# Attention scores moved from full fp32 matmuls to split fp32r operands: new high and low tiles for queries and keys, their handshakes, and later zeroing of the scan buffers

A Trainium2 kernel in raw Bass, reviewed for correctness before it was run.

## The reference

~~~python
import jax, jax.numpy as jnp
from jax import lax
import numpy as np
D_MODEL = 1024
BATCH = 1
SEQ = 512
DEPTH = 1
GRID_W = 64
HEAD_DIM = 64
ATTN_HEADS = 8
ATTN_KV_HEADS = 2
ATTN_GROUP = ATTN_HEADS // ATTN_KV_HEADS
ROPE_THETA = 10000.0
Q_BLOCK = 128
HGRN_HEADS = 8
HGRN_KEY_DIM = 64
HGRN_VAL_DIM = 64
HGRN_CHUNK = 32
ATTN_WIDTH = ATTN_HEADS * HEAD_DIM
KV_WIDTH = ATTN_KV_HEADS * HEAD_DIM
HGRN_KW = HGRN_HEADS * HGRN_KEY_DIM
HGRN_VW = HGRN_HEADS * HGRN_VAL_DIM
D_FF = 2816
NORM_EPS = 1e-6
IN_SPLITS = (ATTN_WIDTH, KV_WIDTH, KV_WIDTH, HGRN_KW, HGRN_KW, HGRN_KW, HGRN_VW, HGRN_VW, D_MODEL, D_MODEL)
IN_WIDTH = 3 * KV_WIDTH + ATTN_WIDTH - KV_WIDTH + 3 * HGRN_KW + 2 * HGRN_VW + 2 * D_MODEL
kernel_name = "hybrid_gqa_axial_hgrn2_macaron"
def rmsnorm(x, g):
    x32 = x.astype(jnp.float32)
    y = x32 * lax.rsqrt(jnp.mean(x32 * x32, axis=-1, keepdims=True) + NORM_EPS)
    return (y * g.astype(jnp.float32)).astype(x.dtype)
def swiglu(h, w_gate, w_up, w_down):
    return (jax.nn.silu(h @ w_gate) * (h @ w_up)) @ w_down
def split_columns(p):
    offsets = [int(o) for o in np.cumsum(IN_SPLITS)[:-1]]
    return jnp.split(p, offsets, axis=-1)
def axial_rope_tables(seq_len):
    rows = seq_len // GRID_W
    row = jnp.repeat(jnp.arange(rows, dtype=jnp.float32), GRID_W)
    col = jnp.tile(jnp.arange(GRID_W, dtype=jnp.float32), rows)
    n_freq = HEAD_DIM // 4
    inv = ROPE_THETA ** (-jnp.arange(n_freq, dtype=jnp.float32) / n_freq)
    ang = jnp.concatenate([row[:, None] * inv, col[:, None] * inv], axis=-1)
    return jnp.cos(ang), jnp.sin(ang)
def apply_rope(x, cos, sin):
    x32 = x.astype(jnp.float32)
    x1, x2 = jnp.split(x32, 2, axis=-1)
    c = cos[:, None, :]
    s = sin[:, None, :]
    return jnp.concatenate([x1 * c - x2 * s, x2 * c + x1 * s], axis=-1).astype(x.dtype)
def axial_gqa_attention(q, k, v, q_g, k_g, cos, sin):
    B, S, _ = q.shape
    q = apply_rope(rmsnorm(q.reshape(B, S, ATTN_HEADS, HEAD_DIM), q_g), cos, sin)
    k = apply_rope(rmsnorm(k.reshape(B, S, ATTN_KV_HEADS, HEAD_DIM), k_g), cos, sin)
    v = v.reshape(B, S, ATTN_KV_HEADS, HEAD_DIM)
    q = (q * (HEAD_DIM ** -0.5)).reshape(B, S // Q_BLOCK, Q_BLOCK, ATTN_KV_HEADS, ATTN_GROUP, HEAD_DIM)
    q_blocks = jnp.moveaxis(q, 1, 0)
    def attend(qb):
        s = jnp.einsum('bqgrd,bkgd->bgrqk', qb, k).astype(jnp.float32)
        p = jax.nn.softmax(s, axis=-1).astype(v.dtype)
        return jnp.einsum('bgrqk,bkgd->bqgrd', p, v)
    o = lax.map(attend, q_blocks)
    return jnp.moveaxis(o, 0, 1).reshape(B, S, ATTN_WIDTH)
def gated_scan_chunked(q, k, v, log_f):
    B, H, S, Dk = q.shape
    Dv = v.shape[-1]
    C = HGRN_CHUNK
    N = S // C
    q, k, v, log_f = [t.astype(jnp.float32).reshape(B, H, N, C, t.shape[-1]) for t in (q, k, v, log_f)]
    b = jnp.cumsum(log_f, axis=3)
    b_mid = b[:, :, :, C // 2 - 1:C // 2, :]
    b_last = b[:, :, :, C - 1:, :]
    scores = jnp.einsum('bhntd,bhnsd->bhnts', q * jnp.exp(b - b_mid), k * jnp.exp(b_mid - b))
    lower = jnp.tril(jnp.ones((C, C), dtype=bool))
    scores = jnp.where(lower, scores, 0.0)
    o_intra = jnp.einsum('bhnts,bhnse->bhnte', scores, v)
    contrib = jnp.einsum('bhnsd,bhnse->bhnde', k * jnp.exp(b_last - b), v)
    decay = jnp.exp(b_last[:, :, :, 0, :])
    def step(state, inp):
        dec, add = inp
        return dec[..., None] * state + add, state
    _, states_in = lax.scan(step, jnp.zeros((B, H, Dk, Dv), jnp.float32),
                            (jnp.moveaxis(decay, 2, 0), jnp.moveaxis(contrib, 2, 0)))
    states_in = jnp.moveaxis(states_in, 0, 2)
    o_inter = jnp.einsum('bhntd,bhnde->bhnte', q * jnp.exp(b), states_in)
    return (o_intra + o_inter).reshape(B, H, S, Dv)
def hgrn2_bidirectional(q, f_fwd, f_bwd, i, g, lb, norm_g):
    B, S, _ = q.shape
    def heads(t, d):
        return t.reshape(B, S, HGRN_HEADS, d).transpose(0, 2, 1, 3)
    qh = heads(jax.nn.silu(q), HGRN_KEY_DIM)
    vh = heads(i, HGRN_VAL_DIM)
    def direction(f_logits, lb_dir, reverse):
        f = lb_dir + (1.0 - lb_dir) * jax.nn.sigmoid(f_logits.astype(jnp.float32))
        kh = heads(1.0 - f, HGRN_KEY_DIM)
        lfh = heads(jnp.log(f), HGRN_KEY_DIM)
        ts = (qh, kh, vh, lfh)
        if reverse:
            ts = tuple(jnp.flip(t, axis=2) for t in ts)
        o = gated_scan_chunked(*ts)
        return jnp.flip(o, axis=2) if reverse else o
    o = direction(f_fwd, lb[0], False) + direction(f_bwd, lb[1], True)
    o = rmsnorm(o.transpose(0, 2, 1, 3), norm_g.reshape(HGRN_HEADS, HGRN_VAL_DIM))
    o = o.reshape(B, S, HGRN_VW) * jax.nn.silu(g.astype(jnp.float32))
    return o.astype(g.dtype)
def setup_inputs(seed: int = 0) -> dict:
    key = jax.random.key(seed)
    ks = jax.random.split(key, 20)
    f32 = jnp.float32
    def w(k, shape, fan_in):
        return jax.random.normal(k, shape, f32) * (fan_in ** -0.5)
    def gain(k, shape):
        return 1.0 + 0.02 * jax.random.normal(k, shape, f32)
    return {
        "x": jax.random.normal(ks[0], (BATCH, SEQ, D_MODEL), f32),
        "ffn1_norm_g": gain(ks[1], (DEPTH, D_MODEL)),
        "ffn1_w_gate": w(ks[2], (DEPTH, D_MODEL, D_FF), D_MODEL),
        "ffn1_w_up": w(ks[3], (DEPTH, D_MODEL, D_FF), D_MODEL),
        "ffn1_w_down": w(ks[4], (DEPTH, D_FF, D_MODEL), D_FF),
        "mix_norm_g": gain(ks[5], (DEPTH, D_MODEL)),
        "w_in": w(ks[6], (DEPTH, D_MODEL, IN_WIDTH), D_MODEL),
        "q_norm_g": gain(ks[7], (DEPTH, HEAD_DIM)),
        "k_norm_g": gain(ks[8], (DEPTH, HEAD_DIM)),
        "hgrn_lb_logits": 0.1 * jax.random.normal(ks[9], (2, DEPTH + 1, HGRN_KW), f32),
        "hgrn_out_norm_g": gain(ks[10], (DEPTH, HGRN_VW)),
        "w_branch_attn": w(ks[11], (DEPTH, ATTN_WIDTH, D_MODEL), ATTN_WIDTH),
        "w_branch_hgrn": w(ks[12], (DEPTH, HGRN_VW, D_MODEL), HGRN_VW),
        "w_out": w(ks[13], (DEPTH, D_MODEL, D_MODEL), D_MODEL),
        "ffn2_norm_g": gain(ks[14], (DEPTH, D_MODEL)),
        "ffn2_w_gate": w(ks[15], (DEPTH, D_MODEL, D_FF), D_MODEL),
        "ffn2_w_up": w(ks[16], (DEPTH, D_MODEL, D_FF), D_MODEL),
        "ffn2_w_down": w(ks[17], (DEPTH, D_FF, D_MODEL), D_FF),
        "final_norm_g": gain(ks[18], (D_MODEL,)),
    }
def reference(x, ffn1_norm_g, ffn1_w_gate, ffn1_w_up, ffn1_w_down, mix_norm_g, w_in,
              q_norm_g, k_norm_g, hgrn_lb_logits, hgrn_out_norm_g, w_branch_attn,
              w_branch_hgrn, w_out, ffn2_norm_g, ffn2_w_gate, ffn2_w_up, ffn2_w_down,
              final_norm_g):
    S = x.shape[1]
    cos, sin = axial_rope_tables(S)
    lb_all = jnp.cumsum(jax.nn.softmax(hgrn_lb_logits.astype(jnp.float32), axis=1), axis=1)
    for l in range(DEPTH):
        x = x + 0.5 * swiglu(rmsnorm(x, ffn1_norm_g[l]), ffn1_w_gate[l], ffn1_w_up[l], ffn1_w_down[l])
        h = rmsnorm(x, mix_norm_g[l])
        aq, ak, av, hq, hff, hfb, hi, hg, ga, gb = split_columns(h @ w_in[l])
        y_attn = axial_gqa_attention(aq, ak, av, q_norm_g[l], k_norm_g[l], cos, sin) @ w_branch_attn[l]
        y_hgrn = hgrn2_bidirectional(hq, hff, hfb, hi, hg, lb_all[:, l, :], hgrn_out_norm_g[l]) @ w_branch_hgrn[l]
        merged = jax.nn.sigmoid(ga) * y_attn + jax.nn.sigmoid(gb) * y_hgrn
        x = x + merged @ w_out[l]
        x = x + 0.5 * swiglu(rmsnorm(x, ffn2_norm_g[l]), ffn2_w_gate[l], ffn2_w_up[l], ffn2_w_down[l])
    return rmsnorm(x, final_norm_g)
_drawn_inputs = setup_inputs
def setup_inputs(seed=0):
    import zlib
    import numpy as np
    out = dict(_drawn_inputs(seed))
    spreads = {}
    factors = {'ffn1_norm_g': 5.869,
     'mix_norm_g': 5.759,
     'q_norm_g': 8.0,
     'k_norm_g': 8.0,
     'hgrn_lb_logits': 8.0,
     'hgrn_out_norm_g': 8.0,
     'ffn2_norm_g': 7.548,
     'final_norm_g': 2.91}
    for name, (base, spread) in spreads.items():
        noise = np.random.default_rng([zlib.crc32(name.encode()), seed]).standard_normal(out[name].shape)
        drawn = base * np.exp(spread * noise) if base else spread * noise
        out[name] = __import__('jax').numpy.asarray(drawn.astype(out[name].dtype))
    for name, factor in factors.items():
        out[name] = (out[name] * factor).astype(out[name].dtype)
    return out
~~~

## The kernel before

This version passed the check below.

Parts that the change does not touch are left out, as marked.

~~~python
from contextlib import ExitStack
import numpy as np
import concourse.bass as bass
from concourse import mybir
F32 = mybir.dt.float32
F32R = mybir.dt.float32r
I32 = mybir.dt.int32
U32 = mybir.dt.uint32
ALU = mybir.AluOpType
ACT = mybir.ActivationFunctionType
AX = mybir.AxisListType
P = 128
D, S, FF = 1024, 512, 2816
HD = 64
NH, NKV = 8, 2
HH = 8
CHUNK = 32
SUPER = 2 * CHUNK
NSUP = S // SUPER
EPS = 1e-6
ROOT_D = D ** -0.5
KT = D // P
FT = FF // P
ST = S // P
UW = KT * P
DW = FT // 2 * P
RAW_SLOTS, W_SLOTS, AHEAD = 2, 4, 3
PAIRS = HH // 2
LINE = 256
STREAMS = [("up1", 2 * FT, UW), ("down1", 2 * KT, DW), ("proj", 26, UW), ("gates", 2 * KT, UW),
           ("branch", KT, UW),
           ("wout", KT, UW), ("up2", 2 * FT, UW), ("down2", FT, UW)]
BASE, WIDTH = {}, []
for _name, _count, _width in STREAMS:
    BASE[_name] = len(WIDTH)
    WIDTH += [_width] * _count
UNITS = len(WIDTH)
PROJ = ([("av", 0), ("ak", 0)] + [("aq", t) for t in range(4)] + [("hi", t) for t in range(4)]
        + [("hf", h) for h in range(4)] + [("hq", t) for t in range(4)]
        + [("hf", h) for h in range(4, HH)] + [("hg", t) for t in range(4)])
V_TILES = {i: w for w, i in enumerate(i for i, (kind, _) in enumerate(PROJ) if kind in ("av", "hi"))}
FIRST_ITEM = 9
GATES_ATTN, GATES_SILU, GATES_TILE = [0, 1], [2, 3, 4], [[5], [6], [7], [8], [9], [10, 11], [12], [13]]
GATE_PLACES = ([("x", n) for n in range(6)] + [("hq", 0), ("spare", 0), ("hgate", 0), ("hq", 1), ("hq", 2), ("hgate", 1),
               ("k_in0", 0), ("hq", 3), ("hgate", 2), ("k_in1", 0)])
GATES_LAST = [14, 15]
TILES = 2 * PAIRS
SCRATCH = 2048
ITEMS = 4 * ST
MIX_CONSTS = [("cos", S), ("sin", S), ("keep", S), ("mask", 2 * P), ("head_mean", P)]
MIX_COLS = sum(w for _, w in MIX_CONSTS)
def build(nc, xT_in, up1, down1, proj, gates, branch, wout, up2, down2, mix_const, small_const, gains, gain_row, lb_logits, x_spill, out):
    with ExitStack() as ctx:
        def sb(name, shape, dt=F32):
            return ctx.enter_context(nc.sbuf_tensor(name, shape, dt))
        def sem(name):
            return ctx.enter_context(nc.semaphore(name))
        small = sb("small", [P, 2 * P])
# ... lines 59 to 79 left out
        REGION = 110 * 1024
# ... lines 81 to 97 left out
        hq, hgate = at("hq", 32, [P, 4, S]), at("hgate", 40, [P, 4, S])
        v_h = at("v_h", 48, [P, ST, S])
        consts = at("consts", 56, [P, MIX_COLS])
        c = {}
        col = 0
        for name, width in MIX_CONSTS:
            c[name] = consts[:, col:col + width]
            col += width
        qk = at("qk", 64, [P, 5, S])
        v_a = at("v_a", 74, [P, ST, P])
        prob = at("prob", 76, [P, 2, S])
        prob_t = at("prob_t", 80, [P, 2, ST, P])
        q_cos = prob
        q_swap = [at("q_swap0", 16, [P, S]), at("q_swap1", 18, [P, S])]
        v_tmp = at("v_tmp", 85, [P, S])
        q_sq, q_ms, q_rs, q_t = (at(n, 87 + 2 * i, [P, S]) for i, n in enumerate(("q_sq", "q_ms", "q_rs", "q_t")))
        silu_tmp = [q_sq, q_ms, q_rs, q_t]
        k_in = [at("k_in0", 64, [P, S]), sq_sum]
        b_cum = [at("b_cum0", 66, [P, S]), at("b_cum1", 68, [P, S])]
        q_pad = [at("q_pad0", 78, [P, 7, S])[:, 0:7:6, :], xT[:, 6:8, :]]
        k_sc = [at("k_sc0", 70, [P, S]), at("k_sc1", 72, [P, S])]
        q_sc, k_end = at("q_sc", 74, [P, S]), at("k_end", 76, [P, S])
        k_nat = [at("k_nat0", 80, [P, ST, P]), at("k_nat1", 88, [P, ST, P])]
        kq_far = at("kq_far", 82, [P, NSUP, 2, CHUNK])
        state = [at("state0", 84, [P, HD, NSUP]), at("state1", 86, [P, HD, NSUP])]
        sc_m = [at("sc_m0", 96, [P, 2, S]), at("sc_m1", 100, [P, 2, S])]
        decay = [at("decay0", 104, [P, S])[:], at("decay1", 106, [P, S])[:]]
        spare = at("spare", 108, [P, 1, S])
        o_ms, o_rs = at("o_ms", 92, [P, S]), at("o_rs", 94, [P, S])
        o_t = at("o_t", 56, [P, S])
        o_u = at("o_u", 58, [P, S])
# ... lines 129 to 132 left out
        ps = ctx.enter_context(nc.psum_tensor("ps", [P, 8, S], F32))
        UP_BANKS, RES_BANKS, MEAN_BANK, Y_BANKS = (0, 2), 4, 6, (6, 7)
        XT_BANKS, TOK_BANKS = (4, 5, 7), (4, 0)
        raw_loaded = [sem(f"raw_loaded{i}") for i in range(RAW_SLOTS)]
        x_loaded = [sem(f"x_loaded{n}") for n in range(KT)]
        const_loaded, small_loaded, mix_loaded = sem("const_loaded"), sem("small_loaded"), sem("mix_loaded")
        hi_done, lo_done, unit_done = sem("hi_done"), sem("lo_done"), sem("unit_done")
        x_done, sq_done, sum_done = sem("x_done"), sem("sq_done"), sem("sum_done")
        hh_done, h_done, mean_done = sem("hh_done"), sem("h_done"), sem("mean_done")
        rv_done, rln_done, ry_done, rs_done = sem("rv_done"), sem("rln_done"), sem("ry_done"), sem("rs_done")
        gate_read, up_read, sig_done = sem("gate_read"), sem("up_read"), sem("sig_done")
        prod_done, act_done, ghi_done, glo_done = sem("prod_done"), sem("act_done"), sem("ghi_done"), sem("glo_done")
        dve_seq, act_seq, pool_seq = sem("dve_seq"), sem("act_seq"), sem("pool_seq")
        lb_loaded, lb_exp, lb_ready = sem("lb_loaded"), sem("lb_exp"), sem("lb_ready")
        proj_read = sem("proj_read")
        vt_done, vn_done = sem("vt_done"), sem("vn_done")
        qsq_done, qms_done, qeps_done, qr_done = sem("qsq_done"), sem("qms_done"), sem("qeps_done"), sem("qr_done")
        cos_done = sem("cos_done")
        qn_done, rope_done = sem("qn_done"), sem("rope_done")
        qswap_done = [sem(f"qswap_done{i}") for i in range(2)]
        s_done, nm_done, p_done, pt_done = sem("s_done"), sem("nm_done"), sem("p_done"), sem("pt_done")
        pta_done, ptb_done, pv_done = sem("pta_done"), sem("ptb_done"), sem("pv_done")
        inv_done, pn_done, yahi_done, yalo_done = sem("inv_done"), sem("pn_done"), sem("yahi_done"), sem("yalo_done")
        fs_done, sl_done, sil_done = sem("fs_done"), sem("sl_done"), sem("sil_done")
        k_done, lf_done, b_done = sem("k_done"), sem("lf_done"), sem("b_done")
        d1_done, d3_done = sem("d1_done"), sem("d3_done")
        fd_done, fac_done, kfar_done, qfar_done = sem("fd_done"), sem("fac_done"), sem("kfar_done"), sem("qfar_done")
        e5_done = sem("e5_done")
        e1_done, e2_done, e3_done, e4_done = sem("e1_done"), sem("e2_done"), sem("e3_done"), sem("e4_done")
        qs_done, ks_done, ke_done, qe_done = sem("qs_done"), sem("ks_done"), sem("ke_done"), sem("qe_done")
        sc_done, scm_done, kt_done, kn_done = sem("sc_done"), sem("scm_done"), sem("kt_done"), sem("kn_done")
        zero_done, con_done, state_done = sem("zero_done"), sem("con_done"), sem("state_done")
        o_done, osq_done, oms_done = sem("o_done"), sem("osq_done"), sem("oms_done")
        ocp_done, pad_zeroed = sem("ocp_done"), sem("pad_zeroed")
# ... lines 167 to 177 left out
        FIRST_UNITS, PARTS, PART, WARM, WARM_BANK = 2, 4, UW // 4, 11, 7
        PART_BEHIND = [1, 3, 4]
        RAW_CREDIT, W_CREDIT, BANK_CREDIT = RAW_SLOTS, W_SLOTS, 2
# ... lines 181 to 184 left out
        def _(sp):
# ... lines 186 to 206 left out
            for name, count, width in STREAMS:
                if name == "proj":
                    for i in range(count):
                        if 8 <= i <= 12:
                            m = i - 8
                            sp.wait_ge(qn_done, m + 1)
                            if m >= 2:
                                sp.wait_ge(rope_done, m - 1)
                            for at_row in range(0, P, 32):
                                sp.dma_start(q_swap[m % 2][at_row:at_row + 32, :],
                                             qk[at_row ^ 32:(at_row ^ 32) + 32, m, :]).then_inc(qswap_done[m % 2], 16)
                        sp.wait_ge(lo_done, BASE[name] + i + 1)
                        sp.dma_start(raw[:, i % 2, 0:width], proj[i, :, :]).then_inc(raw_loaded[i % 2], 16)
# ... lines 220 to 230 left out
                sp.dma_start(out[t, :, S:D], x_tok[:, t, S:D]).then_inc(out_stored, 16)
            sp.wait_ge(out_stored, 16 * 2 * ST)
        @block.gpsimd
        def _(pool):
            nc.gpsimd.memset(g_lo[:, 0, :].bitcast(F32), 0.0).then_inc(warm_ready, 1)
            def accumulate(first, a):
                pool.wait_ge(sq_done, a + 1)
                if first:
                    nc.gpsimd.tensor_copy(sq_sum[:], sq[:]).then_inc(sum_done, 1)
                else:
                    pool.wait_ge(sum_done, a)
                    nc.gpsimd.tensor_tensor(sq_sum[:], sq_sum[:], sq[:], ALU.add).then_inc(sum_done, 1)
            pool.wait_ge(mean_done, 1)
            for n in range(KT):
                accumulate(n == 0, 8 + n)
            for d in range(2):
                nc.gpsimd.memset(decay[d], 0.0).then_inc(zero_done, 1)
            for masked in sc_m:
                nc.gpsimd.memset(masked[:], 0.0).then_inc(zero_done, 1)
            pool.wait_ge(mix_loaded, 16)
            for m in range(5):
                pool.wait_ge(qn_done, m + 1)
                if m >= 2:
                    pool.wait_ge(rope_done, m - 1)
                nc.gpsimd.tensor_tensor(q_cos[:, m % 2, :], qk[:, m, :], c["cos"], ALU.mult).then_inc(cos_done, 1)
            supers = lambda t: t.rearrange("p (n c) -> p n c", c=SUPER)
            def to_end(u):
                pool.wait_ge(b_done, u + 1)
                b3 = supers(b_cum[u % 2][:])
                if u >= 2:
                    pool.wait_ge(kfar_done, u - 1)
                upper, lower = (b3[:, :, 16:33:16], b3[:, :, 32:49:16]) if u % 2 else (b3[:, :, 31:48:16], b3[:, :, 15:32:16])
                nc.gpsimd.tensor_tensor(fac[:, u % 2, :, :], upper, lower, ALU.subtract).then_inc(fd_done, 1)
                if u == 0:
                    pool.wait_ge(pt_done, 2 * ITEMS)
                else:
                    pool.wait_ge(kt_done, u)
                end = b3[:, :, 0 if u % 2 else SUPER - 1]
                nc.gpsimd.tensor_tensor(supers(k_end[:]), end.unsqueeze(2).to_broadcast([P, NSUP, SUPER]), b3,
                                        ALU.subtract).then_inc(d3_done, 1)
            def query(u):
                pool.wait_ge(e1_done, u + 1)
                pool.wait_ge(sil_done, u // 2 + 1)
                nc.gpsimd.tensor_tensor(q_sc[:], q_sc[:], hq[:, u // 2, :], ALU.mult).then_inc(qs_done, 1)
                pool.wait_ge(qs_done, u + 1)
                pool.wait_ge(fac_done, u + 1)
                late = 1 - u % 2
                nc.gpsimd.tensor_tensor(kq_far[:, :, late, :], supers(q_sc[:])[:, :, CHUNK * late:CHUNK * (late + 1)],
                                        fac[:, u % 2, :, late].unsqueeze(2).to_broadcast([P, NSUP, CHUNK]), ALU.mult).then_inc(qfar_done, 1)
            def key_to_end(u):
                pool.wait_ge(e3_done, u + 1)
                pool.wait_ge(k_done, u + 1)
                nc.gpsimd.tensor_tensor(k_end[:], k_end[:], k_in[u % 2][:], ALU.mult).then_inc(ke_done, 1)
            def gate_outputs(t):
                pool.wait_ge(osq_done, t + 1)
                pool.wait_ge(sil_done, HH)
                nc.gpsimd.tensor_tensor(o_t[:], o_t[:], hgate[:, t, :], ALU.mult).then_inc(og_done, 1)
            pool.wait_ge(spilled, 16)
            nc.gpsimd.memset(q_pad[1], 0.0).then_inc(pad_zeroed, 1)
            pool.wait_ge(sil_done, HH)
            pool.wait_ge(pt_done, 2 * ITEMS)
            nc.gpsimd.memset(q_pad[0], 0.0).then_inc(pad_zeroed, 1)
            to_end(0)
            query(0)
            key_to_end(0)
            pool.wait_ge(sil_done, HH)
            pool.wait_ge(pv_done, ITEMS)
            for masked in k_nat:
                nc.gpsimd.memset(masked[:], 0.0).then_inc(zero_done, 1)
            to_end(1)
            for u in range(TILES - 1):
# ... lines 302 to 307 left out
            gate_outputs(PAIRS - 1)
            pool.wait_ge(mean_done, 2)
            for n in range(KT):
                accumulate(n == 0, 16 + n)
            pool.wait_ge(grow_loaded, 16)
            for t in range(ST):
                pool.wait_ge(tsq_done, t + 1)
                nc.gpsimd.tensor_tensor(x_tok[:, t, 0:S], x_tok[:, t, 0:S], out_gain[:, 0:S], ALU.mult).then_inc(tgain_done, 1)
        @block.scalar
        def _(act):
            A = nc.scalar.activation
# ... lines 319 to 326 left out
            def split_hi(cst, it=0, width=None):
# ... lines 328 to 332 left out
                act.wait_ge(unit_done, cst + 1 + 4 * it)
                A(w_hi[:, cst % 4, 0:width], raw[:, cst % 2, 0:width], ACT.Copy).then_inc(hi_done, 1)
            def x_tile(r, it, q, split):
                n = 2 * it + q
# ... lines 337 to 343 left out
            def x_to_tokens(groups):
                for g in groups:
                    act.wait_ge(xt_done, g + 1)
                    A(x_tok[:, g // 2, S * (g % 2):S * (g % 2 + 1)], ps[:, XT_BANKS[g % 3], :], ACT.Copy).then_inc(xtok_done, 1)
            def down_tokens():
                base = BASE["down2"]
# ... lines 350 to 357 left out
                for t in range(ST):
# ... lines 359 to 368 left out
                    act.wait_ge(tgain_done, t + 1)
                    A(x_tok[:, t, 0:S], x_tok[:, t, 0:S], ACT.Copy, scale=tok_y[:, t:t + 1]).then_inc(out_act, 1)
                act.wait_ge(out_act, ST)
                act.dma_start(out[ST - 1, :, 0:S], x_tok[:, ST - 1, 0:S]).then_inc(out_stored, 16)
            def rms_estimate(m):
                act.wait_ge(mean_done, m + 1)
                A(sq[:], ps[:, MEAN_BANK, :], ACT.Copy, scale=1.0 / D, bias=EPS).then_inc(rv_done, 1)
                act.wait_ge(rv_done, m + 1)
                A(rs[:], sq[:], ACT.Ln).then_inc(rln_done, 1)
                act.wait_ge(rln_done, m + 1)
                A(rs[:], rs[:], ACT.Exp, scale=-0.5).then_inc(ry_done, 1)
            def ffn(k):
                base, f0 = BASE[f"up{k}"], FT * (k - 1)
                def up_body(it, first=False, groups=()):
                    for q in range(2):
                        if q:
# ... lines 385 to 393 left out
                        act.wait_ge(act_done, f + 1)
                        A(g_hi[:, 2 * it + q, :], un[:], ACT.Copy).then_inc(ghi_done, 1)
                if k == 1:
                    up_body(0, True)
# ... lines 398 to 420 left out
            def first_parts(h):
                part = slice(PART * h, PART * (h + 1))
                for i in range(FIRST_UNITS):
                    act.wait_ge(raw_loaded[i] if h == PARTS - 1 else part_loaded[h][i], 16)
                    A(w_hi[:, i, part], raw[:, i, part], ACT.Copy).then_inc(first_hi, 1)
            first_parts(0)
            act.wait_ge(const_loaded, 16)
            for n in range(KT):
                act.wait_ge(x_loaded[n], 16)
                A(h_hi[:, n, :], xT[:, n, :], ACT.Copy, scale=gain[:, n:n + 1]).then_inc(hh_done, 1)
                if n in PART_BEHIND:
                    first_parts(PART_BEHIND.index(n) + 1)
            for n in range(KT):
                if n >= 3:
                    act.wait_ge(sum_done, n - 1)
                A((sq, un)[n % 2][:] if n else sq_sum[:], xT[:, n, :], ACT.Square).then_inc(sq_done, 1)
                if n == 2:
                    split_hi(2)
            ffn(1)
            def prob_t_copy(q):
                act.wait_ge(pt_done, 2 * q + 1)
                if q:
                    act.wait_ge(pv_done, q)
                A(prob_t[:, 0, :, :].rearrange("p a b -> p (a b)"), ps[:, 4, :], ACT.Copy).then_inc(pta_done, 1)
            def exp_scores(q):
                for a in range(2):
                    act.wait_ge(nm_done, 2 * q + 1 + a)
                    if q:
                        act.wait_ge(pt_done, 2 * q - 1 + a)
                    A(prob[:, a, :], ps[:, 2 + a, :], ACT.Exp, bias=neg_max[:, q, a:a + 1],
                      accum_out=prob_sum[:, q, a:a + 1]).then_inc(p_done, 1)
            def normalize_probs(q):
                act.wait_ge(inv_done, q + 1)
                for a in range(2):
                    A(prob[:, a, :], prob[:, a, :], ACT.Copy, scale=inv_sum[:, q, a:a + 1]).then_inc(pn_done, 1)
            def y_hi(t):
                act.wait_ge(pv_done, 4 * t + 4)
                A(ya_hi[:, t, :], ps[:, Y_BANKS[t % 2], :], ACT.Copy).then_inc(yahi_done, 1)
            def sigmoids():
                act.wait_ge(proj_read, len(PROJ) + BANK_CREDIT)
# ... lines 461 to 470 left out
            base = BASE["proj"]
            for i, (kind, t) in enumerate(PROJ):
                if i == 2:
                    act.wait_ge(lb_ready, 1)
                    A(lbt[:], lbt[:], ACT.Exp).then_inc(lb_exp, 1)
                if 3 <= i <= 7:
                    m = i - 3
                    act.wait_ge(qms_done, m + 1)
                    if m:
                        act.wait_ge(qn_done, m)
                    A(q_ms[:], ps[:, 4, :], ACT.Copy, bias=EPS).then_inc(qeps_done, 1)
                    act.wait_ge(qeps_done, m + 1)
                    A(q_rs[:], q_ms[:], ACT.Ln).then_inc(act_seq, 1)
                    act.wait_ge(act_seq, m + 1)
                    A(q_rs[:], q_rs[:], ACT.Exp, scale=-0.5).then_inc(qr_done, 1)
                if 0 <= i - FIRST_ITEM - 1 < ITEMS:
                    normalize_probs(i - FIRST_ITEM - 1)
                for n in {0: (0, 1), 1: ()}.get(i, (i,)):
                    split_hi(base + n + AHEAD)
                if i == 0:
                    rms_estimate(1)
                if kind in ("ak", "aq"):
                    m = i - 1
                    act.wait_ge(proj_read, i + 1 + BANK_CREDIT)
                    if m:
                        act.wait_ge(qms_done, m)
                    A(q_sq[:], qk[:, m, :], ACT.Square).then_inc(qsq_done, 1)
                w = V_TILES.get(i - 1)
                if w is not None:
                    act.wait_ge(vt_done, w + 1)
                    vt = ps[:, 7, :].rearrange("p (a b) -> p a b", b=P)
                    A(v_a[:] if w == 0 else v_h[:, :, P * (w - 1):P * w], vt, ACT.Copy).then_inc(vn_done, 1)
                q = i - FIRST_ITEM
                if q >= 6 and q % 4 == 2:
# ... lines 505 to 510 left out
            def log_f(u):
# ... lines 512 to 514 left out
                else:
                    act.wait_ge(s_done, 2 * ITEMS)
                act.wait_ge(fs_done, u + 1)
                A(k_in[u % 2][:], forget[:, u, :], ACT.Identity, bias=one_minus_lb[:, u:u + 1],
                  scale=lb_minus_one[:, u:u + 1]).then_inc(k_done, 1)
                A(forget[:, u, :], forget[:, u, :], ACT.Ln, bias=lb[:, u:u + 1], scale=one_minus_lb[:, u:u + 1]).then_inc(lf_done, 1)
            def exponentials(u):
                act.wait_ge(d1_done, u + 1)
                if u == 0:
                    act.wait_ge(pv_done, ITEMS)
                    act.wait_ge(zero_done, 4)
                if u:
                    act.wait_ge(sc_done, u)
# ... lines 528 to 539 left out
                A(decay[u % 2].rearrange("p (e n) -> p e n", n=NSUP)[:, :, n],
                  ends.unsqueeze(1).to_broadcast([P, HD, NSUP - 1]), ACT.Exp).then_inc(e5_done, 1)
                act.wait_ge(e5_done, u + 1)
                A(b[:], b[:], ACT.Exp).then_inc(e4_done, 1)
            def norm_exp(t):
                act.wait_ge(oms_done, t + 1)
                A(o_ms[:], ps[:, 6, :], ACT.Copy, bias=EPS).then_inc(oeps_done, 1)
                act.wait_ge(oeps_done, t + 1)
                A(o_rs[:], o_ms[:], ACT.Ln).then_inc(act_seq, 1)
# ... lines 549 to 552 left out
            def yb_hi(t):
                act.wait_ge(on_done, t + 1)
                A(yb[:, 2 * t, :], o_u[:], ACT.Copy).then_inc(ybhi_done, 1)
            def keys_to_sbuf(u):
                act.wait_ge(kt_done, u + 1)
                if u:
                    act.wait_ge(con_done, u)
                else:
                    act.wait_ge(zero_done, 6)
                for b, tokens in enumerate(head_rows):
                    A(k_nat[b][tokens, :, :].rearrange("p j c -> p (j c)"), ps[tokens, 6, :], ACT.Copy).then_inc(kn_done, 1)
            def outputs_to_sbuf(t):
                act.wait_ge(o_done, 2 * t + 2)
                if t:
                    act.wait_ge(on_done, t)
                for a, rows in enumerate(head_rows):
                    out = o_t[rows, :].rearrange("p (j b c) -> p j b c", b=2, c=P)
                    for b, from_rows in enumerate(head_rows):
                        A(out[:, :, b, :], ps[from_rows, 7, 2 * P * a:2 * P * (a + 1)].rearrange("p (j c) -> p j c", c=P),
                          ACT.Copy).then_inc(ocp_done, 1)
                act.wait_ge(ocp_done, 4 * t + 4)
                A(o_ms[:], o_t[:], ACT.Square).then_inc(osq_done, 1)
# ... lines 575 to 631 left out
        def _(dve):
            V = nc.vector
# ... lines 634 to 660 left out
            def h_tile(r, it, q):
                n = 2 * it + q
                dve.wait_ge(hh_done, 8 * r + n + 1)
                stt(h_lo[:, n, :], xT[:, n, :], gain[:, bass.ds(8 * r + n, 1)], h_hi[:, n, :].bitcast(F32),
                    ALU.mult, ALU.subtract).then_inc(h_done, 1)
            def residual(r, it, q, done, factor):
                n = 2 * it + q
# ... lines 668 to 701 left out
            def ffn(k):
                base, f0 = BASE[f"up{k}"], FT * (k - 1)
                def up_body(it, first=False):
                    for q in range(2):
                        f = f0 + 2 * it + q
# ... lines 707 to 722 left out
                        dve.wait_ge(ghi_done, f + 1)
                        tt(g_lo[:, 2 * it + q, :], un[:], g_hi[:, 2 * it + q, :].bitcast(F32), ALU.subtract).then_inc(glo_done, 1)
                        dve.wait_ge(glo_done, f + 1)
                up_body(0, True)
# ... lines 727 to 745 left out
            def first_parts(h):
                part = slice(PART * h, PART * (h + 1))
                for i in range(FIRST_UNITS):
                    dve.wait_ge(first_hi, FIRST_UNITS * h + i + 1)
                    tt(w_lo[:, i, part], raw[:, i, part], w_hi[:, i, part].bitcast(F32), ALU.subtract).then_inc(first_lo, 1)
            def first_sum(n):
                dve.wait_ge(sq_done, n + 1)
                dve.wait_ge(sum_done, n)
                tt(sq_sum[:], sq_sum[:], (sq, un)[n % 2][:], ALU.add).then_inc(sum_done, 1)
            first_parts(0)
            for n in range(KT):
                h_tile(0, 0, n)
                if n in PART_BEHIND:
                    first_parts(PART_BEHIND.index(n) + 1)
            dve.wait_ge(sq_done, 1)
            dve.sem_inc(sum_done, 1)
            first_sum(1)
            split_lo(2)
            for n in range(2, KT):
                first_sum(n)
            ffn(1)
            def y_lo(t):
                dve.wait_ge(yahi_done, t + 1)
                tt(ya_lo[:, t, :], ps[:, Y_BANKS[t % 2], :], ya_hi[:, t, :].bitcast(F32), ALU.subtract).then_inc(yalo_done, 1)
            def inverse_sums(q):
                dve.wait_ge(p_done, 2 * q + 2)
                V.reciprocal(inv_sum[:, q, :], prob_sum[:, q, :]).then_inc(inv_done, 1)
            def attention_step(q):
                if 0 <= q - 1 < ITEMS:
                    dve.wait_ge(pt_done, 2 * q)
                    V.tensor_copy(prob_t[:, 1, :, :].rearrange("p a b -> p (a b)"), ps[:, 5, :]).then_inc(ptb_done, 1)
                if 0 <= q < ITEMS:
                    for a in range(2):
                        dve.wait_ge(s_done, 2 * q + 1 + a)
                        V.reduce_max(neg_max[:, q, a:a + 1], ps[:, 2 + a, :], AX.X, negate=True).then_inc(nm_done, 1)
            def lower_bound():
                dve.wait_ge(lb_loaded, 16)
                link(tt(lb[:], lbl[:, 0, :], lbl[:, 1, :], ALU.max))
                tt(lbt[:, 0, :], lbl[:, 0, :], lb[:], ALU.subtract)
                tt(lbt[:, 1, :], lbl[:, 1, :], lb[:], ALU.subtract).then_inc(lb_ready, 1)
                V.tensor_scalar(gq8[:], gain[:, 32:33], HD ** -0.5, None, ALU.mult)
                dve.wait_ge(lb_exp, 1)
# ... lines 788 to 800 left out
            for i, (kind, t) in enumerate(PROJ):
# ... lines 802 to 819 left out
                w = V_TILES.get(i)
                if w:
                    dve.wait_ge(vt_done, w)
                dst = {"av": v_tmp[:], "hi": v_tmp[:], "ak": qk[:, 0, :], "aq": qk[:, min(1 + t, 4), :], "hf": forget[:, t, :],
                       "hq": hq[:, t % 4, :], "hg": hgate[:, t % 4, :]}[kind]
                dve.wait_ge(unit_done, base + i + 1 + W_CREDIT)
                tt(dst, ps[:, i % 2, :], rs[:], ALU.mult).then_inc(proj_read, 1)
                if 4 <= i <= 8:
                    m = i - 4
                    dve.wait_ge(mix_loaded, 16)
                    dve.wait_ge(qswap_done[m % 2], 64 * (m // 2 + 1))
                    link(tt(q_t[:], q_swap[m % 2][:], c["sin"], ALU.mult))
                    dve.wait_ge(cos_done, m + 1)
                    tt(qk[:, m, :], q_cos[:, m % 2, :], q_t[:], ALU.add).then_inc(rope_done, 1)
                    dve.wait_ge(rope_done, m + 1)
                attention_step(i - FIRST_ITEM)
            gate_base = BASE["gates"]
            def gate_lo(g):
                split_lo(gate_base + g + AHEAD)
            def gate_evac(g):
                if g == 0:
                    dve.wait_ge(spilled, 16)
                dve.wait_ge(unit_done, gate_base + g + 1 + W_CREDIT)
                tt(gate_at[g], ps[:, g % 2, :], rs[:], ALU.mult).then_inc(proj_read, 1)
            chunks = lambda t: t.rearrange("p (n c) -> p n c", c=CHUNK)
            supers = lambda t: t.rearrange("p (n c) -> p n c", c=SUPER)
            def cumulate(u):
                b, turn = b_cum[u % 2], slice(None, None, -1 if u % 2 else 1)
                dve.wait_ge(lf_done, u + 1)
                V.tensor_tensor_scan(b[:, turn], c["keep"], forget[:, u, turn], 0.0, ALU.mult, ALU.add).then_inc(b_done, 1)
                dve.wait_ge(b_done, u + 1)
                b3 = chunks(b[:])
                mid = b3[:, :, CHUNK // 2 if u % 2 else CHUNK // 2 - 1]
                tt(chunks(k_sc[u % 2][:]), b3, mid.unsqueeze(2).to_broadcast([P, 2 * NSUP, CHUNK]), ALU.subtract).then_inc(d1_done, 1)
            def normalize(t):
                dve.wait_ge(oy_done, t + 1)
# ... lines 856 to 860 left out
            def yb_lo(t):
                dve.wait_ge(ybhi_done, t + 1)
                tt(yb[:, 2 * t + 1, :], o_u[:], yb[:, 2 * t, :].bitcast(F32), ALU.subtract).then_inc(yblo_done, 1)
                dve.wait_ge(yblo_done, t + 1)
            def query_key(u):
# ... lines 866 to 873 left out
            def query_from_edge(u):
# ... lines 875 to 879 left out
                for a, rows in enumerate(head_rows):
                    tt(q_pad[u % 2][rows, a, :], b_cum[u % 2][rows, :], hq[rows, u // 2, :], ALU.mult).then_inc(qe_done, 1)
            def mask_scores(u):
                dve.wait_ge(sc_done, u + 1)
# ... lines 884 to 889 left out
            def scan_states(u):
# ... lines 891 to 895 left out
                con, flat = ps[:, 4 + u % 2, :], state[u % 2][:].rearrange("p e n -> p (e n)")
                V.tensor_tensor_scan(flat[:, turn], decay[u % 2][:, turn], con[:, turn], 0.0, ALU.mult, ALU.add).then_inc(state_done, 1)
            g0, g1 = GATES_ATTN
            dve.wait_ge(s_done, 2 * ITEMS)
            gate_evac(g0)
            for j in range(HH):
# ... lines 902 to 916 left out
            gate_evac(g4)
            dve.wait_ge(zero_done, 4)
            for u in range(TILES):
                t, odd = u // 2, u % 2
# ... lines 921 to 967 left out
        def _(pe):
            T = nc.tensor
# ... lines 970 to 983 left out
            def mean(m):
                pe.wait_ge(sum_done, 8 * m + 8)
                if m == 0:
                    pe.wait_ge(small_loaded, 16)
                T.matmul(ps[:, MEAN_BANK, :], ones, sq_sum[:], start=True, stop=True).then_inc(mean_done, 1)
            def x_transposes(g):
                t, half = g // 2, g % 2
# ... lines 991 to 994 left out
                ins.then_inc(xt_done, 1)
            def token_products(t, half, slot, kp, last=False):
                rows = slice(P * t, P * (t + 1))
                for i in range(2):
# ... lines 999 to 1044 left out
            def ffn(k):
                base, f0, m = BASE[f"up{k}"], FT * (k - 1), 2 * (k - 1)
                def up_body(it, first=False, groups={}):
                    for q in range(2):
                        if first and k == 1 and q == 0:
# ... lines 1050 to 1069 left out
                base = BASE["down1"]
                def down_body(it, first=False):
                    for q in range(2):
                        pe.wait_ge(x_done, 2 * it + q + 1)
                        for w in range(2):
                            cst = base + 2 * q + w
                            pe.wait_ge(lo_done, cst + 4 * it + 1 + RAW_CREDIT)
                            wait = (lambda j: pe.wait_ge(glo_done, f0 + FT // 2 * w + j + 1)) if first and q == 0 else None
                            product(RES_BANKS + q, cst % 4, FT // 2, lambda j: g_hi[:, FT // 2 * w + j, :],
                                    lambda j: g_lo[:, FT // 2 * w + j, :], wait, start=w == 0, stop=w == 1).then_inc(unit_done, 1)
                down_body(0, True)
                with pe.Fori(1, KT // 2) as it:
                    down_body(it)
            pe.wait_ge(warm_ready, 1)
            for _ in range(WARM):
                T.matmul(ps[:, WARM_BANK, :], g_lo[:, 0, 0:P], g_lo[:, 0, :], start=True, stop=True)
            ffn(1)
            base = BASE["proj"]
            def scores(q):
                t, qt = q // 4, q % 4
                if q == 0:
                    pe.wait_ge(rope_done, 5)
                for a in range(2):
                    if q:
                        pe.wait_ge(p_done, 2 * q - 1 + a)
                    rows = slice(HD * a, HD * (a + 1))
                    T.matmul(ps[:, 2 + a, :], qk[rows, 1 + t, P * qt:P * (qt + 1)], qk[rows, 0, :],
                             start=True, stop=True).then_inc(s_done, 1)
            def prob_transposes(q):
                for a, ev in ((0, pta_done), (1, ptb_done)):
                    pe.wait_ge(pn_done, 2 * q + 1 + a)
                    if q:
                        pe.wait_ge(ev, q)
                    for j in range(ST):
                        ins = T.transpose(ps[:, 4 + a, P * j:P * (j + 1)], prob[:, a, P * j:P * (j + 1)], ident)
                    ins.then_inc(pt_done, 1)
            def weighted(q):
                t, qt = q // 4, q % 4
                if q == 0:
                    pe.wait_ge(vn_done, 1)
                if q == 4:
                    pe.wait_ge(vn_done, 5)
                if t >= 2 and qt == 0:
# ... lines 1113 to 1128 left out
            for i, (kind, t) in enumerate(PROJ):
# ... lines 1130 to 1145 left out
                if 2 <= i <= 6:
                    m = i - 2
                    pe.wait_ge(qsq_done, m + 1)
                    if m:
                        pe.wait_ge(qeps_done, m)
                    T.matmul(ps[:, 4, :], c["head_mean"], q_sq[:], start=True, stop=True).then_inc(qms_done, 1)
                items(i - FIRST_ITEM)
            def gate_unit(g):
# ... lines 1154 to 1162 left out
            def gate_second_half(g):
                cst = BASE["gates"] + g
                product(g % 2, cst % 4, KT // 2, lambda j: h_hi[:, KT // 2 + j, :], lambda j: h_lo[:, KT // 2 + j, :],
                        start=False, off=KT // 2).then_inc(unit_done, 1)
            for q, g in zip(range(len(PROJ) - FIRST_ITEM, ITEMS + 3), GATES_ATTN):
                gate_unit(g)
# ... lines 1169 to 1171 left out
            def mean_square(t):
                pe.wait_ge(osq_done, t + 1)
                pe.wait_ge(kn_done, 2 * min(2 * t + 3, TILES))
                T.matmul(ps[:, 6, :], c["head_mean"], o_ms[:], start=True, stop=True).then_inc(oms_done, 1)
            def key_transposes(u):
                pe.wait_ge(ke_done, u + 1)
# ... lines 1178 to 1278 left out
def kernel(**inputs):
# ... lines 1280 to 1344 left out
    args = [nc.dram_tensor(f"{k}_dram", v.shape, F32, kind="ExternalInput").ap() for k, v in arrays.items()]
    out = nc.dram_tensor("out_dram", (ST, P, D), F32, kind="ExternalOutput").ap()
    x_spill = nc.dram_tensor("x_spill_dram", (P, KT, S), F32, kind="Internal").ap()
# ... lines 1348 to 1351 left out
~~~

## The change

The attention scores were one fp32 matmul per head, contracting only 64 rows. The new code splits keys and queries into rounded fp32r high parts and fp32r remainders. It stacks a head's query high and low parts on the two partition halves against a doubled key high part, so one full-height matmul gives hi·hi + lo·hi, and a 64-row matmul adds hi·lo. ScalarE makes the high parts and VectorE the remainders during the projection loop. The tiles borrow space from the HGRN scan buffers, whose zeroing moves behind the last score.

~~~diff
--- before.py
+++ after.py
@@ -39,8 +39,9 @@
         + [("hf", h) for h in range(4)] + [("hq", t) for t in range(4)]
         + [("hf", h) for h in range(4, HH)] + [("hg", t) for t in range(4)])
 V_TILES = {i: w for w, i in enumerate(i for i, (kind, _) in enumerate(PROJ) if kind in ("av", "hi"))}
 FIRST_ITEM = 9
+QUERY_AT = [6, 7, FIRST_ITEM + 4, FIRST_ITEM + 8]
 GATES_ATTN, GATES_SILU, GATES_TILE = [0, 1], [2, 3, 4], [[5], [6], [7], [8], [9], [10, 11], [12], [13]]
 GATE_PLACES = ([("x", n) for n in range(6)] + [("hq", 0), ("spare", 0), ("hgate", 0), ("hq", 1), ("hq", 2), ("hgate", 1),
                ("k_in0", 0), ("hq", 3), ("hgate", 2), ("k_in1", 0)])
 GATES_LAST = [14, 15]
@@ -109,8 +110,10 @@
         prob_t = at("prob_t", 80, [P, 2, ST, P])
         q_cos = prob
         q_swap = [at("q_swap0", 16, [P, S]), at("q_swap1", 18, [P, S])]
         v_tmp = at("v_tmp", 85, [P, S])
+        k_twice, k_low = at("k_twice", 95, [P, 2, S], F32R), at("k_low", 107, [P, S], F32R)
+        q_parts = [at("q_parts0", 99, [P, 2, S], F32R), at("q_parts1", 103, [P, 2, S], F32R)]
         q_sq, q_ms, q_rs, q_t = (at(n, 87 + 2 * i, [P, S]) for i, n in enumerate(("q_sq", "q_ms", "q_rs", "q_t")))
         silu_tmp = [q_sq, q_ms, q_rs, q_t]
         k_in = [at("k_in0", 64, [P, S]), sq_sum]
         b_cum = [at("b_cum0", 66, [P, S]), at("b_cum1", 68, [P, S])]
@@ -147,8 +150,9 @@
         proj_read = sem("proj_read")
         vt_done, vn_done = sem("vt_done"), sem("vn_done")
         qsq_done, qms_done, qeps_done, qr_done = sem("qsq_done"), sem("qms_done"), sem("qeps_done"), sem("qr_done")
         cos_done = sem("cos_done")
+        khi_done, klo_done, qhi_done, qlo_done = sem("khi_done"), sem("klo_done"), sem("qhi_done"), sem("qlo_done")
         qn_done, rope_done = sem("qn_done"), sem("rope_done")
         qswap_done = [sem(f"qswap_done{i}") for i in range(2)]
         s_done, nm_done, p_done, pt_done = sem("s_done"), sem("nm_done"), sem("p_done"), sem("pt_done")
         pta_done, ptb_done, pv_done = sem("pta_done"), sem("ptb_done"), sem("pv_done")
@@ -242,18 +246,19 @@
                     nc.gpsimd.tensor_tensor(sq_sum[:], sq_sum[:], sq[:], ALU.add).then_inc(sum_done, 1)
             pool.wait_ge(mean_done, 1)
             for n in range(KT):
                 accumulate(n == 0, 8 + n)
-            for d in range(2):
-                nc.gpsimd.memset(decay[d], 0.0).then_inc(zero_done, 1)
-            for masked in sc_m:
-                nc.gpsimd.memset(masked[:], 0.0).then_inc(zero_done, 1)
             pool.wait_ge(mix_loaded, 16)
             for m in range(5):
                 pool.wait_ge(qn_done, m + 1)
                 if m >= 2:
                     pool.wait_ge(rope_done, m - 1)
                 nc.gpsimd.tensor_tensor(q_cos[:, m % 2, :], qk[:, m, :], c["cos"], ALU.mult).then_inc(cos_done, 1)
+            pool.wait_ge(s_done, 2 * ITEMS)
+            for d in range(2):
+                nc.gpsimd.memset(decay[d], 0.0).then_inc(zero_done, 1)
+            for masked in sc_m:
+                nc.gpsimd.memset(masked[:], 0.0).then_inc(zero_done, 1)
             supers = lambda t: t.rearrange("p (n c) -> p n c", c=SUPER)
             def to_end(u):
                 pool.wait_ge(b_done, u + 1)
                 b3 = supers(b_cum[u % 2][:])
@@ -441,8 +446,19 @@
                 act.wait_ge(pt_done, 2 * q + 1)
                 if q:
                     act.wait_ge(pv_done, q)
                 A(prob_t[:, 0, :, :].rearrange("p a b -> p (a b)"), ps[:, 4, :], ACT.Copy).then_inc(pta_done, 1)
+            def keys_twice():
+                act.wait_ge(rope_done, 1)
+                for a, rows in enumerate(head_rows):
+                    for copy in head_rows:
+                        A(k_twice[copy, a, :], qk[rows, 0, :], ACT.Copy).then_inc(khi_done, 1)
+            def query_hi(t):
+                act.wait_ge(rope_done, t + 2)
+                if t >= 2:
+                    act.wait_ge(s_done, 8 * (t - 1))
+                for a, rows in enumerate(head_rows):
+                    A(q_parts[t % 2][rows, a, :], qk[rows, 1 + t, :], ACT.Copy).then_inc(qhi_done, 1)
             def exp_scores(q):
                 for a in range(2):
                     act.wait_ge(nm_done, 2 * q + 1 + a)
                     if q:
@@ -482,8 +498,12 @@
                     act.wait_ge(qeps_done, m + 1)
                     A(q_rs[:], q_ms[:], ACT.Ln).then_inc(act_seq, 1)
                     act.wait_ge(act_seq, m + 1)
                     A(q_rs[:], q_rs[:], ACT.Exp, scale=-0.5).then_inc(qr_done, 1)
+                if i == 5:
+                    keys_twice()
+                if i in QUERY_AT:
+                    query_hi(QUERY_AT.index(i))
                 if 0 <= i - FIRST_ITEM - 1 < ITEMS:
                     normalize_probs(i - FIRST_ITEM - 1)
                 for n in {0: (0, 1), 1: ()}.get(i, (i,)):
                     split_hi(base + n + AHEAD)
@@ -766,8 +786,17 @@
             ffn(1)
             def y_lo(t):
                 dve.wait_ge(yahi_done, t + 1)
                 tt(ya_lo[:, t, :], ps[:, Y_BANKS[t % 2], :], ya_hi[:, t, :].bitcast(F32), ALU.subtract).then_inc(yalo_done, 1)
+            def keys_low():
+                dve.wait_ge(khi_done, 4)
+                for a, rows in enumerate(head_rows):
+                    tt(k_low[rows, :], qk[rows, 0, :], k_twice[rows, a, :].bitcast(F32), ALU.subtract).then_inc(klo_done, 1)
+            def query_low(t):
+                dve.wait_ge(qhi_done, 2 * t + 2)
+                for a, rows in enumerate(head_rows):
+                    tt(q_parts[t % 2][head_rows[1 - a], a, :], qk[rows, 1 + t, :], q_parts[t % 2][rows, a, :].bitcast(F32),
+                       ALU.subtract).then_inc(qlo_done, 1)
             def inverse_sums(q):
                 dve.wait_ge(p_done, 2 * q + 2)
                 V.reciprocal(inv_sum[:, q, :], prob_sum[:, q, :]).then_inc(inv_done, 1)
             def attention_step(q):
@@ -831,8 +860,13 @@
                     link(tt(q_t[:], q_swap[m % 2][:], c["sin"], ALU.mult))
                     dve.wait_ge(cos_done, m + 1)
                     tt(qk[:, m, :], q_cos[:, m % 2, :], q_t[:], ALU.add).then_inc(rope_done, 1)
                     dve.wait_ge(rope_done, m + 1)
+                if i == 8:
+                    keys_low()
+                    query_low(0)
+                if i in QUERY_AT[1:]:
+                    query_low(QUERY_AT.index(i))
                 attention_step(i - FIRST_ITEM)
             gate_base = BASE["gates"]
             def gate_lo(g):
                 split_lo(gate_base + g + AHEAD)
@@ -1087,15 +1121,18 @@
             base = BASE["proj"]
             def scores(q):
                 t, qt = q // 4, q % 4
                 if q == 0:
-                    pe.wait_ge(rope_done, 5)
+                    pe.wait_ge(klo_done, 2)
+                if qt == 0:
+                    pe.wait_ge(qlo_done, 2 * t + 2)
+                cols = slice(P * qt, P * (qt + 1))
                 for a in range(2):
                     if q:
                         pe.wait_ge(p_done, 2 * q - 1 + a)
-                    rows = slice(HD * a, HD * (a + 1))
-                    T.matmul(ps[:, 2 + a, :], qk[rows, 1 + t, P * qt:P * (qt + 1)], qk[rows, 0, :],
-                             start=True, stop=True).then_inc(s_done, 1)
+                    T.matmul(ps[:, 2 + a, :], q_parts[t % 2][:, a, cols], k_twice[:, a, :], start=True, stop=False)
+                for a, rows in enumerate(head_rows):
+                    T.matmul(ps[:, 2 + a, :], q_parts[t % 2][rows, a, cols], k_low[rows, :], start=False, stop=True).then_inc(s_done, 1)
             def prob_transposes(q):
                 for a, ev in ((0, pta_done), (1, ptb_done)):
                     pe.wait_ge(pn_done, 2 * q + 1 + a)
                     if q:
~~~

## The check

The check is the build for the chip, then a run in the instruction-level simulator with its race detector on. The run must end, and the outputs must be finite and agree with the reference within bounds. The ways it can end:

A. it passes
B. a data race: two accesses to the same memory (SBUF, PSUM or DRAM) that nothing orders, a PSUM bank conflict among them
C. a semaphore race: a wait that different increments can meet, or an increment or clear that is not ordered with a wait and can change what the wait sees
D. deadlock or hang: instructions wait on each other for ever, whether the build finds the cycle, the simulator stops, or the run times out
E. NaN or inf turns up in an output or on the way
F. wrong values: finite, but they differ from the reference by more than the check allows
G. a read of memory that was never written or still holds another tile's data, or an access out of bounds
H. the build refuses the kernel: no space, an operand or instruction that the hardware rules do not allow, or a check of the builder such as low-precision accumulation
I. the chip stops the program with an error

## The review, before the run

**Placement.** In KiB of the region, `k_twice` is 95–99, `q_parts0` 99–103, `q_parts1` 103–107 and `k_low` 107–109, inside 110. They overlap, among others, `sc_m` (96–104), `decay` (104–108) and `spare` (108–110). Pool now zeroes `decay` and `sc_m` after `pool.wait_ge(s_done, 2 * ITEMS)`. Two increments for each of 16 items give 32, so every score read is over. `spare` is a gate target, and VectorE already waits for `s_done` 32 before its first gate evacuation. The `zero_done` counts of 4 and 6 still add up. Safe.

**Algebra.** `q_parts[:, a]` holds q_hi on head a's rows and q_lo on the other half. `k_twice[:, a]` holds k_hi of head a on both halves. The first matmul gives hi·hi + lo·hi, and the second adds q_hi·k_low on head a's rows. Only lo·lo is dropped, as in the usual three-product split. Numerics look safe.

**PSUM.** Bank 2+a opens with `start=True` after `p_done` 2q-1+a, so the previous exponential has read it. The second matmul closes the group and carries `s_done`. The two 64-row matmuls write different banks. Safe.

**Operands.** Both inputs of each VectorE subtraction start on the same rows. Only the output moves to the other half, so the Trainium skill's VectorE page rule about two inputs in different quadrants is not touched. ScalarE already copies across halves in `outputs_to_sbuf`.

**Deadlock.**
- Rope m finishes in VectorE trip m+4.
- ScalarE trip 5 needs `rope_done` 1 (trip 4), trip 6 needs 2 (trip 5), and trip 7 needs 3 (trip 6).
- Those VectorE trips split units 7, 8 and 9, whose high halves ScalarE makes in trips 4, 5 and 6.
- `query_low(1)` in VectorE trip 7 waits for `query_hi(1)` in ScalarE trip 7, which needs only rope from trip 6.
- No cycle is visible.

**Reuse of `q_parts`.** `query_hi(2)` waits for `s_done` 8 (items 0–3) and `query_hi(3)` for 16 (items 4–7). That matches the parity.

**`qhi_done`.** ScalarE runs t = 0, 1, 2, 3 at trips 6, 7, 13, 17. VectorE's waits of 2, 4, 6, 8 therefore name the right tile.

**`qlo_done`: the least trusted place.** `QUERY_AT` is [6, 7, 13, 17]. VectorE runs `if i in QUERY_AT[1:]: query_low(QUERY_AT.index(i))`, so trip 7 executes `query_low(1)`. Only trip 8 executes `keys_low()` and then `query_low(0)`. The real order of t is 1, 0, 2, 3.

PE waits by count, `pe.wait_ge(qlo_done, 2 * t + 2)`, as if the order were 0, 1, 2, 3. For q = 0 it needs `qlo_done` ≥ 2, and `query_low(1)` has already supplied that in trip 7. The other wait, `klo_done` ≥ 2, is met by the second subtraction of `keys_low()`, which VectorE issues before `query_low(0)`.

So PE may start `scores(0)` while VectorE is still to write `q_parts[0][64:128, 0, :]` and `q_parts[0][0:64, 1, :]`. The first matmul reads `q_parts[0][:, a, 0:128]` on all 128 rows. Nothing in the shown lines orders that write before that read.

The later thresholds hold. At t = 1 the count of 4 includes both early tiles, and 6 and 8 are right.

A rescue would need a hidden PE wait in trip 9 on a VectorE event after `query_low(0)`, such as unit 9's `proj_read`. The visible one-trip lag (`V_TILES.get(i - 1)` on ScalarE, head mean m = i-2 on PE) suggests PE waits there for unit 8 only. That evacuation precedes `keys_low()` in trip 8.

All `qlo_done` increments come from VectorE in program order, so the semaphore value is deterministic. The fault is an unordered SBUF access, not a semaphore race. If the read really lands early, stale or unwritten bytes would follow, but the race detector should report first.

Chances: A 9%, B 76%, C 3%, D 2%, E 2%, F 2%, G 3%, H 3%, I 0%.

Forecast: B.

## The result

The version read memory that it had not written, or went out of bounds.

~~~text
RuntimeError: Attempt to read data for sbuf tensor q_parts0_73 (id: 58) accessed memory that's partially uninitialized
~~~

## The repair

A later version passed the same check. Against the failing version:

~~~diff
--- before.py
+++ after.py
@@ -34,18 +34,19 @@
 for _name, _count, _width in STREAMS:
     BASE[_name] = len(WIDTH)
     WIDTH += [_width] * _count
 UNITS = len(WIDTH)
 PROJ = ([("av", 0), ("ak", 0)] + [("aq", t) for t in range(4)] + [("hi", t) for t in range(4)]
         + [("hf", h) for h in range(4)] + [("hq", t) for t in range(4)]
         + [("hf", h) for h in range(4, HH)] + [("hg", t) for t in range(4)])
 V_TILES = {i: w for w, i in enumerate(i for i, (kind, _) in enumerate(PROJ) if kind in ("av", "hi"))}
 FIRST_ITEM = 9
+LOW_AT = [FIRST_ITEM + 1, FIRST_ITEM + 5, FIRST_ITEM + 9]
 QUERY_AT = [6, 7, FIRST_ITEM + 4, FIRST_ITEM + 8]
 GATES_ATTN, GATES_SILU, GATES_TILE = [0, 1], [2, 3, 4], [[5], [6], [7], [8], [9], [10, 11], [12], [13]]
 GATE_PLACES = ([("x", n) for n in range(6)] + [("hq", 0), ("spare", 0), ("hgate", 0), ("hq", 1), ("hq", 2), ("hgate", 1),
                ("k_in0", 0), ("hq", 3), ("hgate", 2), ("k_in1", 0)])
 GATES_LAST = [14, 15]
 TILES = 2 * PAIRS
 SCRATCH = 2048
 ITEMS = 4 * ST
 MIX_CONSTS = [("cos", S), ("sin", S), ("keep", S), ("mask", 2 * P), ("head_mean", P)]
@@ -858,21 +859,21 @@
                     dve.wait_ge(mix_loaded, 16)
                     dve.wait_ge(qswap_done[m % 2], 64 * (m // 2 + 1))
                     link(tt(q_t[:], q_swap[m % 2][:], c["sin"], ALU.mult))
                     dve.wait_ge(cos_done, m + 1)
                     tt(qk[:, m, :], q_cos[:, m % 2, :], q_t[:], ALU.add).then_inc(rope_done, 1)
                     dve.wait_ge(rope_done, m + 1)
                 if i == 8:
                     keys_low()
                     query_low(0)
-                if i in QUERY_AT[1:]:
-                    query_low(QUERY_AT.index(i))
                 attention_step(i - FIRST_ITEM)
+                if i in LOW_AT:
+                    query_low(1 + LOW_AT.index(i))
             gate_base = BASE["gates"]
             def gate_lo(g):
                 split_lo(gate_base + g + AHEAD)
             def gate_evac(g):
                 if g == 0:
                     dve.wait_ge(spilled, 16)
                 dve.wait_ge(unit_done, gate_base + g + 1 + W_CREDIT)
                 tt(gate_at[g], ps[:, g % 2, :], rs[:], ALU.mult).then_inc(proj_read, 1)
             chunks = lambda t: t.rearrange("p (n c) -> p n c", c=CHUNK)
~~~

## Which parts matter

Each of these was run through the same check:

- only the part of the repair at lines 43 to 43 (from `QUERY_AT = [6, 7, FIRST_ITEM + 4, FIRST_ITEM + 8]`) of the failing version: read memory that it had not written, or went out of bounds, as before

## Why

**The fault.** `qlo_done` counts finished query remainders, two per tile, but the count does not say which tile. The failing version produces the tiles in another order than the one PE's wait assumes.

On VectorE, `QUERY_AT[1:]` is [7, 13, 17]. The line `query_low(QUERY_AT.index(i))` therefore runs `query_low(1)` in trip 7. `query_low(0)` runs only in trip 8, after `keys_low()`. The order is 1, 0, 2, 3.

On PE, `scores(0)` waits for `klo_done` 2 and then for `pe.wait_ge(qlo_done, 2 * t + 2)`, which is 2 for t = 0. The two increments of `query_low(1)` meet that already in trip 7. The second subtraction of `keys_low()` meets the other wait. VectorE then still has both subtractions of `query_low(0)` ahead of it.

**From there to the message.** The first matmul reads `q_parts[t % 2][:, a, cols]` with t = 0, so it reads `q_parts0` on all rows. `query_hi(0)` has written one row half for each `a`. `query_low(0)` writes the other half, `head_rows[1 - a]`, and has not finished. Half written and half not is what "partially uninitialized" on `q_parts0_73` describes.

The other shown reads of `q_parts0` do not fit:
- `query_low(0)` reads only high parts, after `qhi_done` 2.
- The second matmul of `scores` also reads only high parts. `query_low(1)` had waited for `qhi_done` 4, so they were complete.
- For t = 2 the threshold of 6 needs `query_low(2)` itself, so the count is right again.

**The repair.** `LOW_AT` is [10, 14, 18]. The new line `query_low(1 + LOW_AT.index(i))` runs tiles 1, 2 and 3 in those trips, after `query_low(0)` in trip 8. The order becomes 0, 1, 2, 3, and `qlo_done` 2 can come only from `query_low(0)`. This is a cure: the wait now really orders the write before the read.

The definition of `LOW_AT` alone was run and failed as before. No other line of the failing version uses that name. The hunk that removes `if i in QUERY_AT[1:]:` and adds the later call is therefore necessary, with the definition as its support.

Within that hunk, by the code, the step that matters is tile 1 moving from trip 7 to trip 10. Tiles 2 and 3 moved from trips 13 and 17 to 14 and 18, and all three calls now follow `attention_step`. The counts do not need either change, since those two tiles were already in order. Neither change was tested separately.

A smaller repair would keep the trips and make PE wait for `qlo_done` 4 before the first score. Another would call `query_low(1)` right after `query_low(0)` in trip 8. Both are not run.

**Not settled.** The message names neither the instruction nor `a`, so which of the two full-height matmuls tripped the check is open. It is also open whether the race detector would have objected had the read come later.

## On a chip

Yes. The Trainium skill's architecture page says the engines run in parallel and synchronise only through semaphores, so PE could take leftover bytes as the low halves and give wrong scores for item 0. By the code, later items are covered: their `p_done` waits depend on `nm_done` from `attention_step(0)`, which VectorE issues after `query_low(0)`; how often the chip would lose this race is not shown.

## The review in hindsight

The review named the cause, the order 1, 0, 2, 3 against a wait by count, and the very read that fits the message, but it chose letter B. The step that went wrong is "stale or unwritten bytes would follow, but the race detector should report first." Nothing printed supports that order of checks.

The shown code spoke for G as well, although what earlier phases wrote to that space is left out. It was the first use of `q_parts0`, and `query_hi(0)` had filled only half of the rows for each `a`. The `klo_done` wait can be met while two VectorE subtractions still have to run, so the read could come first. The diff also moves the zeroing of `sc_m`, whose two tiles (96–100 and 100–104) together cover all of `q_parts0`, behind the last score, so the other half held no earlier fill, though reading `sc_m`'s data there would have been G as well. G was given 3%.

The caution about a hidden PE wait was fair, since the body of `items` is left out.

## What to carry to other kernels

When one semaphore counts work on several tiles, write out the producer's real order trip by trip and compare it with the order that the consumer's thresholds assume. Do this above all when different lines of a loop produce different tiles. When a wait can be met by another tile's increments and the buffer is at its first use, expect a read of unwritten memory as readily as a race report.
